# A change to a kernel

A Trainium2 kernel in Tile. Each change is traced through the code before it is run; then its result is given, and at the end why.

## The inputs

From the reference program:

~~~python
D_MODEL = 1024
BATCH = 1
SEQ = 2048
DEPTH = 1
GRID_W = 64
CTX_LEN = 256
CHUNK = 64
GLA_HEADS = 4
GLA_DK = 64
GLA_DV = 128
GLA_GATE_RANK = 16
GLA_GATE_TAU = 16.0
RET_HEADS = 4
RET_DK = 128
RET_DV = 128
RET_GAMMA_EXP0 = 5
ROPE_BASE = 10000.0
N_EXPERTS = 16
EC_CAPACITY_FACTOR = 2
EXPERT_FF = 1408
N_ADA = 6
EPS = 1e-6
GLA_QK = GLA_HEADS * GLA_DK
GLA_V = GLA_HEADS * GLA_DV
RET_QK = RET_HEADS * RET_DK
RET_V = RET_HEADS * RET_DV
MIX_WIDTH = GLA_V + RET_V
IN_WIDTHS = (GLA_QK, GLA_QK, GLA_V, 2 * GLA_GATE_RANK, GLA_V, RET_QK, RET_QK, RET_V, RET_V)
IN_WIDTH = sum(IN_WIDTHS)
IN_SPLIT_POINTS = tuple(int(p) for p in np.cumsum(IN_WIDTHS)[:-1])
kernel_name = 'hybrid_gla_retention_ec_moe_dit_block'
F32 = jnp.float32
_drawn_inputs = setup_inputs
def setup_inputs(seed: int = 0) -> dict:
    key = jax.random.key(seed)
    ks = jax.random.split(key, 24)
    n = lambda k, shape, s: jax.random.normal(k, shape, F32) * s
    logit0 = jnp.asarray(np.log(2.0 ** (RET_GAMMA_EXP0 + np.arange(RET_HEADS)) - 1.0), F32)
    return {
        'x': n(ks[0], (BATCH, SEQ, D_MODEL), 1.0),
        'c': n(ks[1], (BATCH, D_MODEL), 1.0),
        'ctx': n(ks[2], (BATCH, CTX_LEN, D_MODEL), 1.0),
        'c_ctx': n(ks[3], (D_MODEL,), 1.0),
        'w_ada': n(ks[4], (DEPTH, D_MODEL, N_ADA * D_MODEL), 0.02),
        'b_ada': n(ks[5], (DEPTH, N_ADA * D_MODEL), 0.02),
        'norm1_w': 1.0 + n(ks[6], (DEPTH, D_MODEL), 0.02),
        'w_in': n(ks[7], (DEPTH, D_MODEL, IN_WIDTH), D_MODEL ** -0.5),
        'gla_gate_w': n(ks[8], (DEPTH, 2, GLA_GATE_RANK, GLA_QK), GLA_GATE_RANK ** -0.5),
        'gla_gate_b': n(ks[9], (DEPTH, 2, GLA_QK), 0.1),
        'ret_decay_logit': logit0[None, None, :] + n(ks[10], (DEPTH, 2, RET_HEADS), 0.05),
        'gla_norm_w': 1.0 + n(ks[11], (DEPTH, GLA_V), 0.02),
        'ret_norm_w': 1.0 + n(ks[12], (DEPTH, RET_V), 0.02),
        'w_out': n(ks[13], (DEPTH, MIX_WIDTH, D_MODEL), MIX_WIDTH ** -0.5),
        'norm2_w': 1.0 + n(ks[14], (DEPTH, D_MODEL), 0.02),
        'w_router': n(ks[15], (DEPTH, D_MODEL, N_EXPERTS), D_MODEL ** -0.5),
        'w_exp_gate': n(ks[16], (DEPTH, N_EXPERTS, D_MODEL, EXPERT_FF), D_MODEL ** -0.5),
        'w_exp_up': n(ks[17], (DEPTH, N_EXPERTS, D_MODEL, EXPERT_FF), D_MODEL ** -0.5),
        'w_exp_down': n(ks[18], (DEPTH, N_EXPERTS, EXPERT_FF, D_MODEL), EXPERT_FF ** -0.5),
        'final_norm_w': 1.0 + n(ks[19], (D_MODEL,), 0.02),
    }
def setup_inputs(seed=0):
    import zlib
    import numpy as np
    out = dict(_drawn_inputs(seed))
    spreads = {}
    factors = {'norm1_w': 4.719,
     'gla_gate_b': 5.069,
     'gla_norm_w': 8.0,
     'ret_norm_w': 8.0,
     'norm2_w': 5.996,
     'final_norm_w': 2.841}
    for name, (base, spread) in spreads.items():
        noise = np.random.default_rng([zlib.crc32(name.encode()), seed]).standard_normal(out[name].shape)
        drawn = base * np.exp(spread * noise) if base else spread * noise
        out[name] = jnp.asarray(drawn.astype(out[name].dtype))
    for name, factor in factors.items():
        out[name] = (out[name] * factor).astype(out[name].dtype)
    return out
~~~

## The kernel

This version passes the check below. Parts that the changes do not touch are left out, as marked.

~~~python
import numpy as np
from contextlib import ExitStack
import concourse.bass as bass
import concourse.tile as tile
from concourse import mybir
from concourse._compat import with_exitstack
F32 = mybir.dt.float32
F32R = mybir.dt.float32r
BF16 = mybir.dt.bfloat16
I32 = mybir.dt.int32
U8 = mybir.dt.uint8
AF = mybir.ActivationFunctionType
OP = mybir.AluOpType
PSUM = bass.MemoryType.PSUM
DRAM = bass.MemoryType.DRAM
P = 128
D = 1024
KC = D // P
T = 2048
TC = 256
NT = T // P
NE = 16
CAP = 256
# ... lines 24 to 26 left out
C_GQ, C_GK, C_GV, C_GZ, C_GG, C_RQ, C_RK, C_RV, C_RG = 0, 256, 512, 1024, 1056, 1568, 2080, 2592, 3104
RS = 128 ** -0.5
def host_consts():
# ... lines 30 to 51 left out
    c["row1"] = np.broadcast_to((p + 1).astype(np.float32), (P, P)).copy()
    c["slots"] = np.broadcast_to(np.arange(P, dtype=np.float32), (P, P)).copy()
# ... lines 54 to 56 left out
    t = np.arange(T)
    ang = np.concatenate([(t // 64).astype(np.float32)[:, None] * inv, (t % 64).astype(np.float32)[:, None] * inv], 1)
    c["rope"] = np.concatenate([np.cos(ang), np.sin(ang)], 1).astype(np.float32)
    return c
# ... lines 61 to 67 stand in the diff
    cp = pool(ctx, "cp")
    dr = ctx.enter_context(tc.tile_pool(name="dr", bufs=1, space=DRAM))
    mix = ctx.enter_context(ExitStack())
    ps = pool(mix, "ps", space=PSUM)
    def bank(shape, name, tag, bufs):
        return ps.tile(shape, F32, name=name, tag=tag, bufs=bufs)
    pj = lambda shape, name: bank(shape, name, "pj", 2)
    pa = lambda shape, name: bank(shape, name, "pa", 2)
    pb = lambda shape, name: bank(shape, name, "pb", 1)
    pc = lambda shape, name: bank(shape, name, "pc", 1)
    ptr = lambda shape, name: bank(shape, name, "tr", 2)
    def mm(o, l, r, start, stop):
        PE.matmul(o, l, r, start=start, stop=stop)
    def rsqrt(pl, v, n, tag, add, mul):
        x = pl.tile([P, n], F32, name="rq_x", tag=tag + "x")
        V.tensor_scalar(x, v, mul, add, op0=OP.mult, op1=OP.add)
        y = pl.tile([P, n], F32, name="rq_y", tag=tag + "y")
        z = pl.tile([P, n], F32, name="rq_z", tag=tag + "z")
        V.tensor_scalar(z.bitcast(I32), x.bitcast(I32), 1, None, op0=OP.arith_shift_right)
        V.tensor_scalar(y.bitcast(I32), z.bitcast(I32), -1.0, float(0x5F3759DF), op0=OP.mult, op1=OP.add)
        for _ in range(3):
# ... lines 89 to 93 left out
    def rsqrt_act(pl, x, n, tag):
# ... lines 95 to 97 left out
        S.activation(y, y, AF.Exp, scale=-0.5)
        V.tensor_tensor(z, y, y, op=OP.mult)
        V.tensor_tensor(z, z, x, op=OP.mult)
        V.tensor_scalar(z, z, -0.5, 1.5, op0=OP.mult, op1=OP.add)
        V.tensor_tensor(y, y, z, op=OP.mult)
        return y
    def split(hi, lo, x, copy=S.copy, eng=V):
        ci_ = copy(hi, x)
        return ci_, eng.tensor_tensor(lo, x, hi.bitcast(F32), op=OP.subtract)
    def rows_ap(ap, off, ap_):
        return bass.AP(tensor=ap.tensor, offset=ap.offset + off, ap=ap_)
    ident = cp.tile([P, P], F32)
    SY.dma_start(ident, cst["ident"])
    sc = cp.tile([P, KC, 2], F32)
    gsc = cp.tile([P, KC, 2], F32)
    bsc = cp.tile([P, KC, 2], F32)
# ... lines 114 to 123 left out
    def load_w(src, width, off, pl, scale=None, rp=(rawp, "raw"), **on):
        hi = pl.tile([P, KC, 256], F32R, name="whi")
        lo = pl.tile([P, KC, 256], F32R, name="wlo")
        for k2 in range(2):
            raw = rp[0].tile([P, 4, 256], F32, name="raw", tag=rp[1])
            SY.dma_start(raw, rows_ap(src, k2 * 4 * P * width + off, [[width, P], [P * width, 4], [1, 256]]))
            if scale is not None:
                V.tensor_tensor(raw, raw, scale[:, None, :].to_broadcast([P, 4, 256]), op=OP.mult)
            split(hi[:, 4 * k2:4 * k2 + 4], lo[:, 4 * k2:4 * k2 + 4], raw, **on)
        return hi, lo
    hT_hi = [dr.tile([P, KC, 256], F32, name=f"hThi{b}") for b in range(9)]
    hT_lo = [dr.tile([P, KC, 256], F32, name=f"hTlo{b}") for b in range(9)]
# ... lines 136 to 139 left out
    g_cst = [dr.tile([P, 4, P], F32, name=f"gcst{t}") for t in range(2)]
    r_cst = [dr.tile([P, 4, P], F32, name=f"rcst{t}") for t in range(2)]
    r_qt = [dr.tile([P, 4, P], F32, name=f"rqt{t}") for t in range(NT)]
    r_st = [dr.tile([P, 4, P], F32, name=f"rst{t}") for t in range(NT)]
# ... lines 144 to 165 stand in the diff
    xp = pool(gw, "xp", 2, side="right")
    wz = g1.tile([P, KC, 2, 4, 16], F32R)
    def load_x(b, pl, tag):
        src, r_ = (c_in, 0) if b == 0 else (x_in, (b - 1) * 256)
        xs = []
        for i in range(2):
            xt = pl.tile([P, D], F32, name=f"xt{i}", tag=tag)
            SY.dma_start(xt, src[0, r_ + i * P:r_ + i * P + P, :])
            xs.append(xt)
        return xs
    with ExitStack() as ph:
# ... lines 177 to 184 left out
        pr = ptr([P, 512], "prow")
        PE.transpose(pr[:, :r0], rows[:r0], ident[:r0, :r0])
        cols = a1.tile([P, 64], F32)
        S.copy(cols[:, :r0], pr[:, :r0])
        si = S.activation(sc.rearrange("p k s -> p s k"), cols[:, 0:16].rearrange("p (s k) -> p s k", s=2), AF.Silu)
        with tc.issue_after(si.ins):
            S.preload_act_table_set("natural_log_exp_and_others")
        s4 = a1.tile([P, KC, 2, 2], F32R)
        split(s4[:, :, 0], s4[:, :, 1], sc)
        pm = [pj([P, 512], f"pmod{n}") for n in range(2)] + [pa([P, 512], f"pmod{n + 2}") for n in range(2)]
        ada = []
        held = ExitStack()
        for kc in range(KC):
            if kc == KC - 2:
                with tc.issue_after(ada[-1].ins):
                    xs0 = load_x(0, xp, "xt")
            for m in range(2):
                wt = ad.tile([P, D], F32, name="ada")
                ada.append(SY.dma_start(wt, rows_ap(w_ada, kc * P * 6 * D + m * D, [[6 * D, P], [1, D]])))
                whi = ah.tile([P, D], F32R, name="adahi")
                wlo = ah.tile([P, D], F32R, name="adalo")
                split(whi, wlo, wt)
                for n in range(2):
                    for w_ in (whi, wlo):
                        PE.matmul(pm[2 * m + n][0:4], s4[:, kc].rearrange("p a b -> p (a b)"), w_[:, 512 * n:512 * n + 512],
                                  start=(kc == 0 and w_ is whi), stop=(kc == KC - 1 and w_ is wlo))
        held.enter_context(tc.issue_after(ada[-1].ins))
        mr2 = a1.tile([4, 4, 512], F32)
        for n in range(4):
            (S.copy if n % 2 else V.tensor_copy)(mr2[:, n], pm[n][0:4])
        pmt = ptr([P, 16, 2, 2], "pmt")
        mr2f = mr2.rearrange("p a b -> p (a b)")
        for j in range(16):
            PE.transpose(pmt[:, j].rearrange("p a b -> p (a b)"), mr2f[:, j * P:j * P + P], ident[:4, :4])
# ... lines 219 to 223 left out
        gi = V.tensor_tensor(gsc, gsc, cols[:, 16:24, None].to_broadcast([P, KC, 2]), op=OP.mult)
        held.enter_context(tc.issue_after(gi.ins))
        SY.dma_start(pcols, cst["pcols"])
        V.tensor_scalar(nsgn, sgn, -1.0, None, op0=OP.mult)
        wk = load_w(w_in, 3616, C_GK, W1, rp=(ad, "ada"), eng=Q)
        wz_raw = ad.tile([P, KC, 32], F32, name="wz_raw", tag="ada")
        wz_i = SY.dma_start(wz_raw, rows_ap(w_in, C_GZ, [[3616, P], [P * 3616, KC], [1, 32]]))
        wz_r = wz_raw.rearrange("p k (d r) -> p k d r", d=2)
        for n in range(3):
            S.copy(wz[:, :, :, n], wz_r)
        Q.tensor_tensor(wz[:, :, :, 3], wz_r, wz[:, :, :, 0].bitcast(F32), op=OP.subtract)
        wv = [load_w(w_in, 3616, C_GV + 256 * i, W1, rp=(ad, "ada"), copy=V.tensor_copy, eng=Q) for i in range(2)]
        wq = load_w(w_in, 3616, C_GQ, W1, rp=(ad, "ada"), copy=V.tensor_copy, eng=Q)
    with gw:
        gl = pool(gw, "gl", 2)
        g2 = pool(gw, "g2")
        gk = pool(gw, "gk", 2)
        hph = pool(gw, "hph", 2)
# ... lines 242 to 248 stand in the diff
        w2_lo = rawp.tile([66, 2, 256], F32R, name="w2_lo", tag="raw")
        ggw, ggb = a["gla_gate_w"], a["gla_gate_b"]
        for n in range(4):
            SY.dma_start(w2_raw[16 * n:16 * n + 16], rows_ap(ggw, 0, [[256, 16], [16 * 256, 2], [1, 256]]))
        SY.dma_start(w2_raw[64:66], rows_ap(ggb, 0, [[0, 2], [256, 2], [1, 256]]))
        split(w2, w2_lo, w2_raw, copy=V.tensor_copy, eng=Q)
# ... lines 255 to 259 left out
        for n0, n1 in ((0, 4), (4, 6)):
            lmf = gl.tile([P, 4, P], F32, name="lmf", tag="dd", bufs=3)
            SY.dma_start(lmf[:, :n1 - n0], cst["lmask"][:, n0 * P:n1 * P].rearrange("p (a b) -> p a b", b=P))
            V.tensor_copy(lmask[:, n0:n1], lmf[:, :n1 - n0])
        az = [g2.tile([P, 4, P], F32, name=f"az{l}") for l in range(7)]
        for t_ in az:
# ... lines 266 to 274 left out
        hs, blk, chk, last = {}, {}, {}, {}
        def H(b, xs=None):
            si = 1 if b == 0 else 0
            r = {}
            def load():
                r["x"] = xs or load_x(b, xp, "xt")
                r["hi"] = hph.tile([P, KC, 256], F32R, name="hhi")
                r["lo"] = hpl.tile([P, KC, 256], F32R, name="hlo")
                ss = gx.tile([P, 2], F32, name="ss")
                for i in range(2):
                    sq = gx.tile([P, D], BF16, name="sq", tag="ht")
                    S.activation(sq, r["x"][i], AF.Square, accum_out=ss[:, i:i + 1])
                V.tensor_scalar(ss, ss, 1.0 / D, EPS, op0=OP.mult, op1=OP.add)
                rs = rsqrt_act(gx, ss, 2, "xr")
                for i in range(2):
                    V.tensor_scalar(r["x"][i], r["x"][i], rs[:, i:i + 1], None, op0=OP.mult)
            def part(k2):
                def f():
                    pt = (pa if b <= 2 and k2 >= 2 else ptr)([P, 2, 256], "pt")
                    ht = gx.tile([P, 2, 256], F32, name="ht")
                    for k in range(2):
                        kc = 2 * k2 + k
                        for i in range(2):
                            PE.transpose(pt[:, k, i * P:i * P + P], r["x"][i][:, kc * P:kc * P + P], ident)
                    for k in range(2):
                        kc = 2 * k2 + k
                        g_, b_ = gsc[:, kc, si:si + 1], bsc[:, kc, si:si + 1]
                        if b > 2 or k2 % 2 == 0:
                            S.activation(ht[:, k], pt[:, k], AF.Identity, scale=g_, bias=b_)
                        else:
                            V.tensor_scalar(ht[:, k], pt[:, k], g_, b_, op0=OP.mult, op1=OP.add)
                    split(r["hi"][:, 2 * k2:2 * k2 + 2], r["lo"][:, 2 * k2:2 * k2 + 2], ht)
                return f
            def store():
                SY.dma_start(hT_hi[b], r["hi"].bitcast(F32))
                SY.dma_start(hT_lo[b], r["lo"].bitcast(F32))
# ... lines 311 to 348 stand in the diff
            sl = slice(i * P, i * P + P)
            def gates():
                pg = pb([P, 512], "pg")
                for d in range(2):
                    mm(pg[:, 256 * d:256 * d + 256], zt[:, d, sl], w2[:, d], True, True)
                la = gp.tile([P, 512], F32, name="la", bufs=1)
                ab = gp.tile([P, 512], F32, name="ab", bufs=1)
                S.activation(ab, pg, AF.Abs)
                S.activation(ab, ab, AF.Exp, scale=-1.0)
# ... lines 358 to 360 left out
            def sums():
                pcs = pb([P, 2, 2, P], "pcs")
                for d in range(2):
                    for n in range(2):
                        mm(pcs[:, d, n], r["la"][:, 256 * d + P * n:256 * d + P * n + P], tri[:, d], True, True)
                c = ga.tile([P, 4, P], F32, name="cc", bufs=4)
                c2_ = c.rearrange("p (n h) t -> p n h t", h=2)
                for d in range(2):
                    for h in range(2):
                        (S.copy if d else V.tensor_copy)(c2_[64 * d:64 * d + 64, :, h], pcs[64 * h:64 * h + 64, d])
                chk[ci, "c"] = c
                et = gp.tile([P, 4], F32, name="et")
                V.tensor_copy(et[0:64], c[0:64, :, P - 1])
                last["v"] = V.tensor_scalar(et[64:128], c[64:128, :, 0], -1.0, None, op0=OP.mult)
                if t >= 0:
                    eet = eall[:, t]
                else:
                    eet = cp.tile([P, 4], F32, name=f"ebctx{ci}")
                    g_ctxb.append(eet)
                last["s"] = S.activation(eet, et, AF.Exp)
# ... lines 381 to 394 stand in the diff
                old, new = gst[cur[0]], gst[1 - cur[0]]
                cur[0] = 1 - cur[0]
                S.copy(old[64:128], pi[64:128])
                if t >= 0:
                    SY.dma_start(g_st[t], old)
                else:
                    SY.dma_start(g_cst[ci][64:128], old[64:128])
                for hd in range(4):
                    V.scalar_tensor_tensor(new[0:64, hd], old[0:64, hd], r["eet"][0:64, hd:hd + 1], pi[0:64, hd],
                                           op0=OP.mult, op1=OP.add)
# ... lines 405 to 420 stand in the diff
                        r["st"] = gl.tile([P, 4, P], F32, name="st")
                    st = r["st"]
                    dd = gl.tile([P, 4, P], F32, name="dd", bufs=3)
# ... lines 424 to 454 stand in the diff
                    if l == 0:
                        S.copy(st, pscr)
                    else:
                        V.copy_predicated(st, lmask[:, l - 1, None, :].to_broadcast([P, 4, P]), pscr)
                return f
            def fin():
                po = pc([P, 4, P], "po")
                for hd in range(4):
                    mm(po[:, hd], r["st"][:, hd], chk[ci, "v"][:, hd], True, True)
                ot = gl.tile([P, 4, P], F32, name="ot", bufs=1)
# ... lines 465 to 489 stand in the diff
            xl = cp.tile([P, 8], F32)
            SY.dma_start(xl, rows_ap(a["ret_decay_logit"], 0, [[0, P], [1, 8]]))
            tt = cp.tile([P, 8], F32)
# ... lines 493 to 496 left out
            S.activation(tt, tt, AF.Exp, scale=-1.0)
# ... lines 498 to 508 left out
            S.activation(g128, lg, AF.Exp, scale=128.0)
            vsc = cp.tile([P, 4, 2], F32)
            S.activation(vsc[:, :, 0], lg[:, 0:4], AF.Exp, scale=pcols[:, 1:2])
# ... lines 512 to 526 stand in the diff
            SY.dma_start(dbg["qe"], g_qe[0])
            SY.dma_start(dbg["st"][:64], g_st[1][0:64])
            SY.dma_start(dbg["st"][64:], g_st[1][64:128])
            return
# ... lines 531 to 533 left out
    hq = pool(rbx, "hq", 2, side="right")
    rb1 = pool(rbx, "rb1", side="right")
    rb = pool(rbx, "rb", 2, side="right")
    def load_h(ci):
        hi = hq.tile([P, KC, P], F32R, name="hhi")
        lo = hq.tile([P, KC, P], F32R, name="hlo")
        c = slice(ci % 2 * P, ci % 2 * P + P)
        SY.dma_start(hi.bitcast(F32), hT_hi[ci // 2][:, :, c])
        SY.dma_start(lo.bitcast(F32), hT_lo[ci // 2][:, :, c])
        return hi, lo
    nrow = rb1.tile([P, 2, P], F32)
    rB = {}
    def ret_back_init(s_):
        SY.dma_start(nrow, rows_ap(a["ret_norm_w"], 256 * s_, [[0, P], [P, 2], [1, P]]))
        ibs = []
        for ci in range(2):
            ib = rb.tile([P, 2, P], F32, name="rib", tag="rib")
            SY.dma_start(ib, r_cst[ci][:, 2 * s_:2 * s_ + 2])
            ibs.append(ib)
        w = rb.tile([P, 2, P], F32, name="rW")
        for hh in range(2):
            V.scalar_tensor_tensor(w[:, hh], ibs[1][:, hh], g128[:, 4 + 2 * s_ + hh:5 + 2 * s_ + hh], ibs[0][:, hh],
                                   op0=OP.mult, op1=OP.add)
        rB[s_, NT - 1] = w
    def ret_back(s_, t, op_):
        w = rB.pop((s_, t))
        qt = rb.tile([P, 2, P], F32, name="bqt")
        SY.dma_start(qt, r_qt[t][:, 2 * s_:2 * s_ + 2])
        SY.dma_start(op_.rearrange("p a b -> p (a b)"), o_part[t][:, 512 + 256 * s_:768 + 256 * s_])
        po = pc([P, 2, P], "bpo")
        for hh in range(2):
            mm(po[:, hh], qt[:, hh], w[:, hh], True, True)
        if t > 0:
            ib = rb.tile([P, 2, P], F32, name="rib", tag="rib")
            SY.dma_start(ib, r_st[t][:, 2 * s_:2 * s_ + 2])
            w2_ = rb.tile([P, 2, P], F32, name="rW")
            for hh in range(2):
                V.scalar_tensor_tensor(w2_[:, hh], w[:, hh], g128[:, 4 + 2 * s_ + hh:5 + 2 * s_ + hh], ib[:, hh],
                                       op0=OP.mult, op1=OP.add)
            rB[s_, t - 1] = w2_
        st6 = rb.tile([P, 2, 6], F32, name="bst")
        mv = rb.tile([P, 2, 2], F32, name="bmv")
        for hh in range(2):
            V.scalar_tensor_tensor(op_[:, hh], po[:, hh], qbs[:, 2 * s_ + hh:2 * s_ + hh + 1], op_[:, hh],
                                   op0=OP.mult, op1=OP.add)
            V.bn_stats(st6[:, hh], op_[:, hh])
            V.bn_aggr(mv[:, hh], st6[:, hh])
        rs = rsqrt(rb, mv[:, :, 1], 2, "br", EPS, 1.0)
        for hh in range(2):
            V.tensor_scalar(op_[:, hh], op_[:, hh], mv[:, hh, 0:1], rs[:, hh:hh + 1], op0=OP.subtract, op1=OP.mult)
        Q.tensor_tensor(op_, op_, nrow, op=OP.mult)
# ... lines 585 to 589 left out
    with ExitStack() as rw:
# ... lines 591 to 594 left out
        gb = pool(gbs, "gb", 2, side="right")
# ... lines 596 to 600 left out
        def factors():
# ... lines 602 to 604 left out
            for hd in range(4):
                S.activation(gf[:, hd], row1, AF.Exp, scale=lg[:, hd:hd + 1])
                e2 = gb.tile([P, 2, P], F32, name="e2", tag="gqe")
                S.activation(e2[:, 0], relf[:, 0], AF.Exp, scale=lg[:, hd:hd + 1])
                S.activation(e2[:, 1], relf[:, 1], AF.Exp, scale=lg[:, 4 + hd:5 + hd])
# ... lines 610 to 624 left out
        def gla_back(t):
            w = gW.pop(t)
            SY.dma_start(w[0:64], g_st[t][0:64])
            qe = gb.tile([P, 4, P], F32, name="gqe")
            SY.dma_start(qe, g_qe[t])
# ... lines 630 to 632 left out
            for hd in range(4):
                mm(po[:, hd], qe[:, hd], w[:, hd], True, True)
# ... lines 635 to 654 left out
        def ret_proj(s_, ci, h, ws):
            t, t0 = ci - 2, 0
            wv_, wk_, wq_ = ws
            r = {}
            pv = pj([P, 2, P], "rpv")
            proj(pv.rearrange("p a b -> p (a b)"), wv_, h, t0)
            vs = ra.tile([P, 2, 2, P], F32, name="vs")
            for hh in range(2):
                for f in range(2):
                    r["act"] = S.mul(vs[:, hh, f], pv[:, hh], vsc[:, 2 * s_ + hh, f:f + 1])
            pq = pj([P, 2, 2, P], "rpq")
            if t >= 0:
                v = ra.tile([P, 2, P], F32, name="rv")
                S.copy(v, pv)
                r["v"] = v
            proj(pq[:, 1].rearrange("p a b -> p (a b)"), wk_, h, t0)
            if t >= 0:
                proj(pq[:, 0].rearrange("p a b -> p (a b)"), wq_, h, t0)
            qk = ra.tile([P, 4, P], F32, name="qk")
            if t < 0:
                S.copy(qk[:, 2:4], pq[:, 1])
            else:
# ... lines 677 to 680 left out
                pq8 = pq.rearrange("p a b (c d) -> p (a b c) d", c=2)
                V.tensor_tensor(t1, pq8, rope[:, 0:1].to_broadcast([P, 8, 64]), op=OP.mult)
                V.tensor_tensor(t2, pq8, rope[:, 1:2].to_broadcast([P, 8, 64]), op=OP.mult)
                qk8 = qk.rearrange("p a (c d) -> p a c d", c=2)
# ... lines 685 to 688 left out
            r["vs"], r["qk"] = vs, qk
            return r
        def ret_att(s_, ci, r):
            t = ci - 2
            vs, qk = r["vs"], r["qk"]
            pi = pb([P, 2, 2, P], "rpi")
            for hh in range(2):
                mm(pi[:, hh].rearrange("p a b -> p (a b)"), qk[:, 2 + hh], vs[:, hh].rearrange("p a b -> p (a b)"), True, True)
# ... lines 697 to 701 left out
            S.copy(bi, pi[:, :, 1])
            SY.dma_start((r_cst[ci] if t < 0 else r_st[t])[:, 2 * s_:2 * s_ + 2], bi)
            if t >= 0:
                pt = ptr([P, 4, P], "rpt")
                for n in range(4):
                    PE.transpose(pt[:, n], qk[:, n], ident)
                qkT = rl.tile([P, 4, P], F32, name="qkT")
                S.copy(qkT, pt)
                SY.dma_start(r_qt[t][:, 2 * s_:2 * s_ + 2], qkT[:, 0:2])
                qf = rl.tile([P, 2, P], F32, name="rqf")
                Q.tensor_tensor(qf, qkT[:, 0:2], gf[:, 2 * s_:2 * s_ + 2], op=OP.mult)
                pS = pa([P, 2, P], "rps")
                for hh in range(2):
                    mm(pS[:, hh], qkT[:, 2 + hh], qkT[:, hh], True, True)
                sT = rl.tile([P, 2, P], F32, name="rsT")
                V.tensor_tensor(sT, pS, dt[:, 2 * s_:2 * s_ + 2], op=OP.mult)
                po = pa([P, 2, P], "rpo")
                for hh in range(2):
                    mm(po[:, hh], qf[:, hh], old[:, hh], True, False)
                    mm(po[:, hh], sT[:, hh], r["v"][:, hh], False, True)
                ot = rl.tile([P, 2, P], F32, name="rot")
                S.copy(ot, po)
                SY.dma_start(o_part[t][:, 512 + 256 * s_:768 + 256 * s_], ot.rearrange("p a b -> p (a b)"))
            for hh in range(2):
                V.scalar_tensor_tensor(new[:, hh], old[:, hh], g128[:, 2 * s_ + hh:2 * s_ + hh + 1], pi[:, hh, 0],
# ... lines 727 to 729 left out
        def mod_rows(g):
            acc = rl.tile([P, 256], F32, name="macc", bufs=1)
            for k2 in range(2):
                raw = rawp.tile([P, 4, 256], F32, name="raw")
                SY.dma_start(raw, rows_ap(w_ada, k2 * 4 * P * 6 * D + 2 * D + 256 * g, [[6 * D, P], [P * 6 * D, 4], [1, 256]]))
                for k in range(4):
                    kc = 4 * k2 + k
                    if kc == 0:
                        V.tensor_scalar(acc, raw[:, k], sc[:, kc, 0:1], None, op0=OP.mult)
                    else:
                        V.scalar_tensor_tensor(acc, raw[:, k], sc[:, kc, 0:1], acc, op0=OP.mult, op1=OP.add)
            pm_ = ptr([P, 256], "pmr")
# ... lines 742 to 752 left out
        for s_ in range(2):
            for ci in range(18):
                r = ret_proj(s_, ci, load_h(ci), ws[s_])
                if s_ == 0 and ci == 1:
                    with tc.issue_after(r["act"].ins):
                        factors()
                if pend is not None:
                    ret_att(*pend)
                pend = (s_, ci, r)
                if s_ == 0 and ci == 1:
                    gla_back_init()
                if s_ == 0 and ci >= 2:
                    gla_back(NT + 1 - ci)
                if s_ == 1 and ci == 1:
                    ret_back_init(0)
                if s_ == 1 and ci >= 2:
                    t = NT + 1 - ci
                    SY.dma_start(o_nrm[t][:, 512:768], ret_back(0, t, rl.tile([P, 2, P], F32, name="bop")))
                if s_ == 0 and ci in (4, 6, 8):
                    o, pl = {4: (C_RV, W1), 6: (C_RK, Wb), 8: (C_RQ, Wb)}[ci]
                    with tc.issue_after(r["act"].ins):
                        ws[1].append(load_w(w_in, 3616, o + 256, pl))
                if s_ == 1 and ci in (2, 4, 6):
                    wg.append(load_w(w_in, 3616, {2: C_GG, 4: C_GG + 256, 6: C_RG}[ci], W1))
                if s_ == 0 and ci >= 10:
                    mod_rows(ci - 10)
                if s_ == 1 and 1 <= ci < 9:
                    mod_rows(ci + 7)
                if s_ == 1 and ci == 0:
                    gbs.close()
                    W2b = pool(rbx, "w2b", side="right")
                if s_ == 1 and ci in (10, 12):
# ... lines 785 to 796 left out
    with ExitStack() as ew:
# ... lines 798 to 807 left out
        wr = rawp.tile([P, KC, 2, NE], F32R, name="wr", tag="m2", bufs=1)
        wr_raw = rawp.tile([P, KC, NE], F32, name="wr_raw", tag="raw")
# ... lines 810 to 816 left out
        def e_gates(t):
            hi, lo = load_h(t + 2)
            for g in range(2):
                pg = pj([P, 512], "epg")
                for n in range(2):
                    proj(pg[:, 256 * n:256 * n + 256], wg[2 * g + n], (hi, lo), 0)
# ... lines 823 to 825 left out
                if t == 0 and g == 1:
                    with tc.issue_after(si.ins):
# ... lines 828 to 830 left out
        def e_trans(t):
            on = gt[t]
            ohi = eo.tile([P, KC, P], F32R, name="ohi", bufs=1)
            olo = eo.tile([P, KC, P], F32R, name="olo", bufs=1)
            for g in range(2):
                pt = ptr([P, 4, P], "ept")
                for k in range(4):
                    PE.transpose(pt[:, k], on[:, (4 * g + k) * P:(4 * g + k + 1) * P], ident)
# ... lines 839 to 842 left out
        def e_out(t):
# ... lines 844 to 846 left out
            for g in range(2):
                po = pa([P, 512], "epo")
                for n in range(2):
                    proj(po[:, 256 * n:256 * n + 256], wo[2 * g + n], (ohi, olo), 0)
# ... lines 851 to 860 left out
            else:
# ... lines 862 to 865 left out
                with ExitStack() as hold:
                    for g in range(2):
                        c = slice(512 * g, 512 * g + 512)
                        V.scalar_tensor_tensor(h2[:, c], xr[:, c], rs, m4[:, c], op0=OP.mult, op1=OP.mult)
                        hi = V.tensor_tensor(h2[:, c], h2[:, c], m3[:, c], op=OP.add)
# ... lines 871 to 874 left out
        def e_route(t):
# ... lines 876 to 888 left out
            w_ = lambda k: wr[:, k].rearrange("p a b -> p (a b)")
# ... lines 890 to 927 left out
    pairs = {}
# ... lines 929 to 939 left out
    def cast_e(raws):
        res = []
        for n, raw in zip("gud", raws):
            hi = wx.tile([P, D] if n == "d" else [P, KC, P], F32R, name="hi" + n, bufs=3)
# ... lines 944 to 946 left out
    def rest_e(raws, his):
        res = []
        for n, raw, hi in zip("gud", raws, his):
            lo = wx.tile([P, D] if n == "d" else [P, KC, P], F32R, name="lo" + n, bufs=3)
# ... lines 951 to 981 left out
    Q.tensor_scalar(offb, offq[0], 1.0, None, op0=OP.add)
# ... lines 983 to 989 left out
        V.tensor_reduce(mx, af, axis=X, op=OP.max)
        V.tensor_tensor(af, af, mb, op=OP.subtract)
        ei = S.activation(af, af, AF.Exp)
        V.tensor_reduce(mx, af, axis=X, op=OP.add)
        V.reciprocal(mx, mx)
        V.tensor_tensor(af, af, mb, op=OP.mult)
    def halves(src, n, name):
        ib = rt.tile([P, n], I32, name=name + "i")
        hv = rt.tile([P, n], F32, name=name + "h")
        lv = rt.tile([P, n], F32, name=name + "l")
        V.tensor_scalar(ib, src, 15, None, op0=OP.arith_shift_right)
        V.tensor_copy(hv, ib)
        V.tensor_scalar(ib, src, 0x7FFF, None, op0=OP.bitwise_and)
        V.tensor_scalar(lv, ib, 1.0, None, op0=OP.add)
# ... lines 1004 to 1007 left out
        V.scalar_tensor_tensor(y, hv, top, lv, op0=OP.is_equal, op1=OP.mult)
        V.tensor_scalar(z, hv, top, 65536.0, op0=OP.is_gt, op1=OP.mult)
        V.tensor_tensor(y, y, z, op=OP.max)
# ... lines 1011 to 1015 left out
    def route_one(e, dst):
# ... lines 1017 to 1022 left out
        def round_(r):
            def f():
                step = float(1 << (10 - 5 * r))
                cand = g["cand"]
                pn = ptr([P, 31], "pn")
                if e == 0:
                    for h in range(2):
                        ge = rt.tile([P, NT // 2, 31], BF16, name="s_geh", tag="s_ge", bufs=2)
                        v = g["v"][:, h * (NT // 2):(h + 1) * (NT // 2)]
                        V.tensor_tensor(ge, v[:, :, None].to_broadcast([P, NT // 2, 31]),
                                        cand[:, None, :].to_broadcast([P, NT // 2, 31]), op=OP.is_ge)
                        for t in range(NT // 2):
                            mm(pn, one, ge[:, t], h == 0 and t == 0, h == 1 and t == NT // 2 - 1)
                else:
                    ge = rt.tile([P, 31, NT], BF16, name="s_ge", bufs=2)
                    V.tensor_tensor(ge, g["v"][:, None, :].to_broadcast([P, 31, NT]),
                                    cand[:, :, None].to_broadcast([P, 31, NT]), op=OP.is_ge)
                    cs = rt.tile([P, 31], BF16, name="s_cs", bufs=2)
                    with nc.allow_low_precision(reason="counts up to 16 are exact in bfloat16"):
                        V.tensor_reduce(cs, ge, axis=X, op=OP.add)
                    mm(pn, one, cs, True, True)
                if r < 2:
                    nc_ = rt.tile([P, 31], F32, name="s_cand", bufs=2)
                    V.tensor_scalar(nc_, offq[r + 1], g["base"], None, op0=OP.add)
                n = rt.tile([P, 1], F32, name="s_n", bufs=2)
                jn = rt.tile([P, 31], F32, name="s_jn", bufs=2)
                V.tensor_scalar(jn, pn, float(CAP), 0.0, op0=OP.is_ge, op1=OP.add, accum_out=n)
                if r < 2:
                    V.scalar_tensor_tensor(nc_, n.to_broadcast([P, 31]), step, nc_, op0=OP.mult, op1=OP.add)
                    g["cand"] = nc_
                nb = rt.tile([P, 1], F32, name="s_base", bufs=2)
                V.scalar_tensor_tensor(nb, n, step, g["base"], op0=OP.mult, op1=OP.add)
                g["base"] = nb
# ... lines 1056 to 1081 left out
    def parts(es):
        a_, x_ = aff[:, :, es], aux[:, :, es]
# ... lines 1084 to 1091 left out
    def route_all():
# ... lines 1093 to 1101 left out
        def round_(r):
            def f():
                step = float(4 ** (7 - r))
                cand = rt.tile([P, 3], F32, name="gcand", bufs=2)
                for j in range(3):
                    Q.tensor_scalar(cand[:, j:j + 1], g["base"], (j + 1) * step, None, op0=OP.add)
                cs = rt.tile([P, 3], F32, name="gcs", bufs=2)
                for j in range(3):
                    jk = rt.tile([P, 2 * P], BF16, name="gjk", bufs=2)
                    V.tensor_scalar(jk, g["v"], cand[:, j:j + 1], 0.0, op0=OP.is_ge, op1=OP.add, accum_out=cs[:, j:j + 1])
                pn = ptr([P, 3], "gpn")
                mm(pn, same, cs, True, True)
                n = rt.tile([P, 1], F32, name="gn", bufs=2)
                jn = rt.tile([P, 3], F32, name="gjn", bufs=2)
                V.tensor_scalar(jn, pn, float(CAP), 0.0, op0=OP.is_ge, op1=OP.add, accum_out=n)
                nb = rt.tile([P, 1], F32, name="gbase", bufs=2)
                V.scalar_tensor_tensor(nb, n, step, g["base"], op0=OP.mult, op1=OP.add)
                g["base"] = nb
# ... lines 1120 to 1126 left out
        def fin():
# ... lines 1128 to 1187 left out
    def lists(e, oh, am):
# ... lines 1189 to 1200 left out
        return Q.indirect_dma_start(out=dst, out_offset=None, in_=src[:, :],
                                    in_offset=bass.IndirectOffsetOnAxis(ap=idx[:, hf:hf + 1], axis=0))
    def gather(idx, first=False):
        hi = xa.tile([P, KC, CAP], F32R, name="xhi")
        lo = xa.tile([P, KC, CAP], F32R, name="xlo")
# ... lines 1206 to 1212 left out
        for k2 in range(KC // 2):
# ... lines 1214 to 1222 left out
    def expert(e, x, side):
        py = [ps.tile([P, 512], F32, name=f"py{n}", tag=f"py{n}", bufs=1) for n in range(4)]
        def down(f, wd, hh, qs=(0, 1, 2, 3)):
# ... lines 1226 to 1233 left out
        for f in range(NF):
# ... lines 1235 to 1243 left out
            hi_, _ = split(hhi, hlo, sa)
# ... lines 1245 to 1259 left out
    def final_tiles(n):
# ... lines 1261 to 1267 left out
        for i in range(4):
            x_ = ts[i // 2][:, i % 2]
# ... lines 1270 to 1273 left out
        for i in range(4):
            x_ = ts[i // 2][:, i % 2]
# ... lines 1276 to 1290 left out
    for e in range(NE):
        def side(f, e=e):
# ... lines 1293 to 1300 left out
            if e + 1 < NE and f == (6 if e < 2 else 5):
                with tc.high_priority() if e < 2 else ExitStack():
                    i_, g_, _ = lists(e + 1, *nxt["oh"])
# ... lines 1304 to 1314 left out
        py = expert(e, x, side)
# ... lines 1316 to 1326 left out
    for hf in range(2):
# ... lines 1328 to 1335 left out
        s1 = xa.tile([P, 1], F32, name="ls1")
# ... lines 1337 to 1339 left out
        V.scalar_tensor_tensor(y, y, rs, fw, op0=OP.mult, op1=OP.mult)
        Q.indirect_dma_start(out=out[0], out_offset=bass.IndirectOffsetOnAxis(ap=idx[:, hf:hf + 1], axis=0),
                             in_=y, in_offset=None)
# ... lines 1343 to 1349 left out
def kernel(**inputs):
# ... lines 1351 to 1353 left out
    arrays, ins, consts = {}, {}, {}
    for name in _INS:
        v = np.ascontiguousarray(inputs[name])
        arrays[f"in_{name}_dram"] = v
        ins[name] = nc.dram_tensor(f"in_{name}_dram", v.shape, mybir.dt.from_np(v.dtype), kind="ExternalInput").ap()
    for name, v in host_consts().items():
        arrays[f"const_{name}_dram"] = v
        consts[name] = nc.dram_tensor(f"const_{name}_dram", v.shape, mybir.dt.from_np(v.dtype), kind="ExternalInput").ap()
# ... lines 1362 to 1367 left out
~~~

## The check

Each version is built for the chip and then run in the instruction-level simulator with its race detector on. The run must end, and the outputs must be finite and agree with the reference within bounds. A version can fail by a data race, a semaphore race, a deadlock, NaN or inf, wrong values, a read of memory that it has not written, or a refusal by the build. The simulator fills memory that was never written with NaN and refuses most reads of bytes that still belong to an earlier tile. Tile gives a tile its slot at its first write; tiles of one tag take their slots in the order in which the code first writes them, while other ready work may be reordered; a deadlock over slots is found when the kernel is built.

## Change 1, to the kernel above

~~~diff
--- before.py
+++ after.py
@@ -61,7 +61,17 @@
 def kernel_body(ctx, tc, a, cst, out, dbg=None, stop=None):
     nc = tc.nc
     dbg = dbg or {}
-    V, S, Q, PE, SY = nc.vector, nc.scalar, nc.gpsimd, nc.tensor, nc.sync
+    V, S, Q, SY = nc.vector, nc.scalar, nc.gpsimd, nc.sync
+    pe_last = [None]
+    class PE:
+        @staticmethod
+        def matmul(*a_, **k_):
+            pe_last[0] = nc.tensor.matmul(*a_, **k_)
+            return pe_last[0]
+        @staticmethod
+        def transpose(*a_, **k_):
+            pe_last[0] = nc.tensor.transpose(*a_, **k_)
+            return pe_last[0]
     X = mybir.AxisListType.X
     def pool(st, name, bufs=1, **kw):
         return st.enter_context(tc.tile_pool(name=name, bufs=bufs, reuse_waits="tile", **kw))
@@ -144,22 +154,22 @@
     mod_row = dr.tile([1, 4 * D], F32)
     xbuf = dr.tile([T, D], F32)
     h2buf = dr.tile([T, D], F32)
-    def acc3(o, pairs):
-        n = 0
-        for kc in range(KC):
+    def acc3(o, pairs, ks=range(KC)):
+        n = ks[0] * len(pairs)
+        for kc in ks:
             for l, r in pairs:
                 PE.matmul(o, l(kc), r(kc), start=(n == 0), stop=(n == KC * len(pairs) - 1))
                 n += 1
-    def projT(o, w, c0, n, h):
+    def projT(o, w, c0, n, h, ks=range(KC)):
         (whi, wlo), (hi, lo) = w, h
         acc3(o, [(lambda k: whi[:, k, c0:c0 + n], lambda k: hi[:, k]),
                  (lambda k: whi[:, k, c0:c0 + n], lambda k: lo[:, k]),
-                 (lambda k: wlo[:, k, c0:c0 + n], lambda k: hi[:, k])])
-    def proj(o, w, h, t0):
+                 (lambda k: wlo[:, k, c0:c0 + n], lambda k: hi[:, k])], ks)
+    def proj(o, w, h, t0, ks=range(KC)):
         (whi, wlo), (hi, lo) = w, h
         acc3(o, [(lambda k: hi[:, k, t0:t0 + P], lambda k: whi[:, k]),
                  (lambda k: hi[:, k, t0:t0 + P], lambda k: wlo[:, k]),
-                 (lambda k: lo[:, k, t0:t0 + P], lambda k: whi[:, k])])
+                 (lambda k: lo[:, k, t0:t0 + P], lambda k: whi[:, k])], ks)
     gw = ctx.enter_context(ExitStack())
     g1 = pool(gw, "g1", side="right")
     gx = pool(gw, "gx", 2, side="right")
@@ -242,7 +252,6 @@
         hpl = pool(gw, "hpl", 2)
         gp = pool(gw, "gp", 2)
         ga = pool(gw, "ga", 2)
-        xs1 = load_x(1, ga, "q2")
         w2 = g1.tile([66, 2, 256], F32R)
         w2_raw = rawp.tile([66, 2, 256], F32, name="w2_raw", tag="raw")
         held.enter_context(tc.issue_after(wz_i.ins))
@@ -311,38 +320,53 @@
                 hs[b] = (r["hi"], r["lo"])
             return [load] + [part(k2) for k2 in range(KC // 2)] + [store]
         def PJ(b):
+            KH = (range(0, KC // 2), range(KC // 2, KC))
             def qk(w, name, scale, pr_):
-                def f():
-                    if pr_ == 0:
-                        blk[b, name] = (gk if name == "k2" else ga).tile([P, 4, 256], F32, name=name)
-                    dst = blk[b, name]
-                    pq = pj([P, 256], "p" + name)
-                    projT(pq, w, pr_ * P, P, hs[b])
+                r = {}
+                def f(ks):
+                    if (b, "kq") not in blk:
+                        blk[b, "kq"] = gk.tile([P, 2, 2, 4, P], F32, name="kq")
+                    if ks[0] == 0:
+                        r["pq"] = pj([P, 256], "p" + name)
+                    dst, pq = blk[b, "kq"], r["pq"]
+                    projT(pq, w, pr_ * P, P, hs[b], ks)
+                    if ks[0] == 0:
+                        return
+                    s0, s1 = (0, 1) if name == "k2" else (1, 0)
                     for hh in range(2):
-                        i = pq[hh * 64:hh * 64 + 64]
-                        S.mul(dst[0:64, 2 * pr_ + hh], i, scale)
-                        V.tensor_scalar(dst[64:128, 2 * pr_ + hh], i, scale, None, op0=OP.mult)
-                return f
-            def z():
+                        i = pq[hh * 64:hh * 64 + 64].rearrange("p (c t) -> p c t", c=2)
+                        S.mul(dst[0:64, :, s0, 2 * pr_ + hh], i, scale)
+                        V.tensor_scalar(dst[64:128, :, s1, 2 * pr_ + hh], i, scale, None, op0=OP.mult)
+                return [lambda ks=ks: f(ks) for ks in KH]
+            rz = {}
+            def z(ks):
                 hi, lo = hs[b]
                 w_ = lambda k: wz[:, k].rearrange("p a b c -> p (a b c)")
-                pz = ptr([P, 256], "pz")
-                acc3(pz, [(w_, lambda k: hi[:, k]), (w_, lambda k: lo[:, k])])
+                if ks[0] == 0:
+                    rz["pz"] = ptr([P, 256], "pz")
+                pz = rz["pz"]
+                acc3(pz, [(w_, lambda k: hi[:, k]), (w_, lambda k: lo[:, k])], ks)
+                if ks[0] == 0:
+                    return
                 for d in range(2):
                     S.copy(zt[0:64, d], pz[64 * d:64 * d + 64])
                 for d in range(2):
                     V.tensor_tensor(zt[32:48, d], pz[64 * d + 32:64 * d + 48], zt[32:48, d].bitcast(F32), op=OP.subtract)
             def vv(i):
-                def f():
-                    pv = pj([P, 2, 256], "pv")
-                    for n in range(2):
-                        proj(pv[:, n], wv[n], hs[b], i * P)
-                    v = ga.tile([P, 4, P], F32, name="v", bufs=4)
-                    S.copy(v, pv.rearrange("p a (b c) -> p (a b) c", b=2))
-                    chk[2 * b + i, "v"] = v
-                return f
-            return ([qk(wk, "k2", 1.0, n) for n in range(2)] + ([qk(wq, "q2", 0.125, n) for n in range(2)] if b else []),
-                    [z], [vv(0), vv(1)])
+                r = {}
+                def f(n, ks):
+                    if n == 0 and ks[0] == 0:
+                        r["pv"] = pj([P, 2, 256], "pv")
+                    pv = r["pv"]
+                    proj(pv[:, n], wv[n], hs[b], i * P, ks)
+                    if n == 1 and ks[0]:
+                        v = ga.tile([P, 4, P], F32, name="v")
+                        S.copy(v, pv.rearrange("p a (b c) -> p (a b) c", b=2))
+                        chk[2 * b + i, "v"] = v
+                return [lambda n=n, ks=ks: f(n, ks) for n in range(2) for ks in KH]
+            return (qk(wk, "k2", 1.0, 0) + qk(wk, "k2", 1.0, 1)
+                    + (qk(wq, "q2", 0.125, 0) + qk(wq, "q2", 0.125, 1) if b else []),
+                    [lambda ks=ks: z(ks) for ks in KH], vv(0) + vv(1))
         def PRO(ci):
             t, b, i = ci - 2, ci // 2, ci % 2
             r = {}
@@ -381,14 +405,18 @@
                 ke = gp.tile([P, 4, P], F32, name="ke", tag="ke")
                 for hd in range(4):
                     S.activation(ke[:, hd], c[:, hd], AF.Exp, scale=nsgn, bias=et[:, hd:hd + 1])
-                V.tensor_tensor(ke, ke, blk[b, "k2"][:, :, sl], op=OP.mult)
+                kq = blk[b, "kq"]
+                V.tensor_tensor(ke[0:64], ke[0:64], kq[0:64, i, 0], op=OP.mult)
+                Q.tensor_tensor(ke[64:128], ke[64:128], kq[64:128, i, 1], op=OP.mult)
                 r["ke"], r["eet"] = ke, eet
-            def state():
+            def turn():
                 pkt = ptr([P, 4, P], "pkt")
                 for hd in range(4):
                     PE.transpose(pkt[:, hd], r["ke"][:, hd], ident)
-                kd = gp.tile([P, 4, P], F32, name="kd", tag="ke")
-                S.copy(kd, pkt)
+                r["kd"] = gp.tile([P, 4, P], F32, name="kd", tag="ke")
+                S.copy(r["kd"], pkt)
+            def state():
+                kd = r["kd"]
                 pi = pc([P, 4, P], "pi")
                 for hd in range(4):
                     mm(pi[:, hd], kd[:, hd], chk[ci, "v"][:, hd], True, True)
@@ -405,16 +433,24 @@
             def query():
                 qe = gp.tile([P, 4, P], F32, name="qe", bufs=1)
                 S.activation(qe, chk[ci, "c"], AF.Exp, scale=sgn)
-                V.tensor_tensor(qe, qe, blk[b, "q2"][:, :, sl], op=OP.mult)
+                kq = blk[b, "kq"]
+                V.tensor_tensor(qe[0:64], qe[0:64], kq[0:64, i, 1], op=OP.mult)
+                Q.tensor_tensor(qe[64:128], qe[64:128], kq[64:128, i, 0], op=OP.mult)
                 SY.dma_start(g_qe[t], qe)
-            return [gates, sums, state] + ([query] if t >= 0 else [])
+            return {"G": gates, "C": sums, "T": turn, "I": state, "Q": query}
+        def halves_of(x, h):
+            f = x if len(x.shape) == 3 else None
+            m = 4 * P // (2 * h)
+            a = x.ap
+            step = h if f is not None else h + 4 * P
+            return bass.AP(tensor=x.tensor, offset=x.offset, ap=[a[0], [step, 2], [2 * h, m], [1, h]])
         def LV(ci):
             t, b, i = ci - 2, ci // 2, ci % 2
             sl = slice(i * P, i * P + P)
             r = {}
             def level(l):
                 def f():
-                    k2, q2, c = blk[b, "k2"][:, :, sl], blk[b, "q2"][:, :, sl], chk[ci, "c"]
+                    kq, c = blk[b, "kq"][:, i], chk[ci, "c"]
                     h = 64 >> l
                     nb = P // (2 * h)
                     if l == 0:
@@ -424,31 +460,28 @@
                     bq = gl.tile([P, 4, P], F32, name="bq", bufs=3)
                     c4 = c.rearrange("p a (n x) -> p (a n) x", n=nb)
                     d4 = dd.rearrange("p a (n x) -> p (a n) x", n=nb)
-                    a5 = az[l].rearrange("p a (n x) -> p a n x", n=nb)
-                    d5 = dd.rearrange("p a (n x) -> p a n x", n=nb)
-                    b5 = bq.rearrange("p a (n x) -> p a n x", n=nb)
-                    k5 = k2.rearrange("p a (n x) -> p a n x", n=nb)
-                    q5 = q2.rearrange("p a (n x) -> p a n x", n=nb)
                     F_, B_, lo_, up_ = slice(0, 64), slice(64, 128), slice(0, h), slice(h, 2 * h)
-                    v5 = lambda x_, p_, s_: x_[p_, :, 0, s_] if nb == 1 else x_[p_, :, :, s_]
+                    v4 = lambda x_, p_, s_: x_.rearrange("p a (n x) -> p (a n) x", n=nb)[p_, :, s_]
                     if h > 1:
                         ref = c4[:, :, h - 1:h]
                         Q.tensor_tensor(d4[:, :, h:], c4[:, :, h:], ref.to_broadcast([P, 4 * nb, h]), op=OP.subtract)
                         Q.tensor_tensor(d4[:, :, :h], ref.to_broadcast([P, 4 * nb, h]), c4[:, :, :h], op=OP.subtract)
                         S.activation(dd, dd, AF.Exp)
-                        V.tensor_tensor(v5(a5, F_, lo_), v5(d5, F_, lo_), v5(k5, F_, lo_), op=OP.mult)
-                        Q.tensor_tensor(v5(a5, B_, up_), v5(d5, B_, up_), v5(k5, B_, up_), op=OP.mult)
-                        V.tensor_tensor(bq, dd, q2, op=OP.mult)
+                        V.tensor_tensor(halves_of(bq, h), halves_of(dd, h), halves_of(kq, h), op=OP.mult)
+                        S.copy(v4(az[l], F_, lo_), v4(bq, F_, lo_))
+                        Q.tensor_copy(v4(az[l], B_, up_), v4(bq, B_, up_))
                     else:
+                        kf, qf, kb, qb = kq[F_, 0], kq[F_, 1], kq[B_, 1], kq[B_, 0]
                         Q.tensor_tensor(d4[:, :, 0:1], c4[:, :, 1:2], c4[:, :, 0:1], op=OP.subtract)
                         S.activation(d4[:, :, 1:2], d4[:, :, 0:1], AF.Exp)
-                        S.mul(a5[F_, :, :, lo_], k5[F_, :, :, lo_], 2.0)
-                        S.mul(a5[B_, :, :, up_], k5[B_, :, :, up_], 2.0)
-                        S.copy(b5[F_, :, :, lo_], q5[F_, :, :, lo_])
-                        S.copy(b5[B_, :, :, up_], q5[B_, :, :, up_])
+                        w4 = lambda x_, s_: x_.rearrange("p a (n x) -> p (a n) x", n=nb)[:, :, s_]
+                        S.mul(v4(az[l], F_, lo_), w4(kf, lo_), 2.0)
+                        S.mul(v4(az[l], B_, up_), w4(kb, up_), 2.0)
+                        S.copy(v4(bq, F_, lo_), w4(qf, lo_))
+                        S.copy(v4(bq, B_, up_), w4(qb, up_))
                         V.tensor_scalar(d4[:, :, 1:2], d4[:, :, 1:2], 0.5, None, op0=OP.mult)
-                        V.tensor_tensor(b5[F_, :, :, up_], d5[F_, :, :, up_], q5[F_, :, :, up_], op=OP.mult)
-                        V.tensor_tensor(b5[B_, :, :, lo_], d5[B_, :, :, up_], q5[B_, :, :, lo_], op=OP.mult)
+                        V.tensor_tensor(v4(bq, F_, up_), v4(dd, F_, up_), w4(qf, up_), op=OP.mult)
+                        V.tensor_tensor(v4(bq, B_, lo_), v4(dd, B_, up_), w4(qb, lo_), op=OP.mult)
                     pscr = pa([P, 4, P], "pscr")
                     for hd in range(4):
                         mm(pscr[:, hd], az[l][:, hd], bq[:, hd], True, True)
@@ -465,25 +498,30 @@
                 S.copy(ot, po)
                 SY.dma_start(o_part[t][:, 0:512], ot.rearrange("p a b -> p (a b)"))
             return [level(l) for l in range(7)] + [fin]
-        def run(steps):
+        def run(*steps):
             for f in steps:
-                f()
+                with tc.issue_after(pe_last[0].ins):
+                    f()
         nblk = 3 if stop == "gla" else 9
         ws0 = []
         def early_w(o):
             with tc.high_priority():
                 ws0.append(load_w(w_in, 3616, o, W1, eng=Q))
-        def merge(*lists):
-            keyed = [((i + 0.5) / len(l), n, f) for n, l in enumerate(lists) for i, f in enumerate(l)]
-            return [f for _, _, f in sorted(keyed, key=lambda x: x[:2])]
-        run(H(0, xs0))
-        p0, p1 = PJ(0), PJ(1)
-        run(p0[0] + p0[1] + p0[2])
-        run(H(1, xs1))
-        run(PRO(0) + PRO(1))
-        run(p1[0] + p1[1] + p1[2])
-        run(H(2))
-        run(PRO(2))
+        pj_, pro = {}, {}
+        def start_block(b):
+            pj_[b] = PJ(b)
+            for ci in (2 * b, 2 * b + 1):
+                pro[ci] = PRO(ci)
+        start_block(0)
+        start_block(1)
+        K0, Z0, V0 = pj_[0]
+        K1, Z1, _ = pj_[1]
+        h1 = H(1)
+        for f in H(0, xs0):
+            f()
+        run(*Z0, *K0, h1[0], pro[0]["G"], *V0[:2], h1[1], pro[0]["C"], *V0[2:4], h1[2], pro[1]["G"], *V0[4:6],
+            h1[3], pro[0]["T"], pro[1]["C"], *V0[6:], h1[4], h1[5], pro[0]["I"], *Z1, *K1[:2], pro[1]["T"], *K1[2:4],
+            pro[2]["G"], pro[1]["I"], *K1[4:6], pro[2]["C"], *K1[6:], pro[2]["Q"])
         with tc.issue_after(last["s"].ins), tc.issue_after(last["v"].ins):
             g128 = cp.tile([P, 8], F32)
             qbs = cp.tile([P, 4], F32)
@@ -512,15 +550,33 @@
             S.activation(vsc[:, :, 1], lg[:, 4:8], AF.Exp, scale=pcols[:, 2:3])
             V.tensor_scalar(vsc, vsc, RS, None, op0=OP.mult)
             S.activation(qbs, lg[:, 4:8], AF.Exp, scale=pcols[:, 3:4])
+        none = lambda: None
+        fin = none
         for b in range(1, nblk):
-            pn = PJ(b + 1) if b + 1 < nblk else ([], [], [])
-            run(merge(LV(2 * b), pn[0], PRO(2 * b + 1)))
-            side = []
+            v = pj_[b][2]
+            more = b + 1 < nblk
+            if more:
+                start_block(b + 1)
+                kq, z, h = pj_[b + 1][0], pj_[b + 1][1], H(b + 1)
+                nx = pro[2 * b + 2]
+            else:
+                kq, z, h, nx = [none] * 8, [none] * 2, [none] * 6, {"G": none, "C": none, "Q": none}
+            lv, p0, p1 = LV(2 * b), pro[2 * b], pro[2 * b + 1]
+            h[0]()
+            run(v[0], v[1], fin, lv[0], p1["G"], v[2], p0["T"], lv[1], v[3], p1["C"], p1["Q"], lv[2], v[4], p0["I"],
+                lv[3], h[1], v[5], lv[4], h[2], v[6], lv[5], h[3], v[7], lv[6], h[4], h[5])
+            fin = lv[7]
+            lv = LV(2 * b + 1)
+            run(z[0], z[1], fin, lv[0], kq[0], kq[1], lv[1], p1["T"], kq[2], nx["G"], lv[2], kq[3], p1["I"], lv[3])
             if b == nblk - 2:
-                side = [lambda o=o: early_w(o) for o in (C_RV, C_RK, C_RQ)]
-            run(pn[1])
-            run(merge(LV(2 * b + 1), pn[2], H(b + 2) if b + 2 < nblk else [],
-                      PRO(2 * b + 2) if b + 1 < nblk else [], side))
+                early_w(C_RV)
+            run(kq[4], kq[5], lv[4], nx["C"], kq[6], lv[5], kq[7], nx["Q"], lv[6])
+            if b == nblk - 2:
+                early_w(C_RK)
+            if b == nblk - 1:
+                early_w(C_RQ)
+            fin = lv[7]
+        run(fin)
         if stop == "gla":
             SY.dma_start(dbg["hT"], hT_hi[1])
             SY.dma_start(dbg["op"], o_part[0][:, 0:512])
~~~

### Trace

1. Hunks in diff order.
- `PE` becomes a class that wraps `matmul` and `transpose` and keeps the last result in `pe_last[0]`.
- `acc3`, `projT`, `proj` take `ks`, so a chain may be split in two.
- `xs1 = load_x(1, ga, "q2")` goes.
- `PJ`: tiles `k2` (pool `gk`) and `q2` (`ga`) become one `kq` `[P,2,2,4,P]` in `gk`; steps come in halves; `v` goes from `bufs=4` to the pool's 2.
- `PRO`: `ke` is multiplied in two parts, V and Q; `state` splits into `turn` and `state`; it returns a dict.
- `query` reads `kq`; `halves_of` builds raw APs.
- `LV`: one product fills `bq`, and copies feed `az`.
- `run` orders PE steps; `merge` goes; the schedule is written by hand.

2. Split chains. `n = ks[0] * len(pairs)`: `projT` and `proj` start the second half at 4·3 = 12 and end at 23 = 8·3−1, where `stop` is set. `z` has two pairs: 8 to 15. `start` is set only at n = 0. In `pv`, the n=0 group ends (v[1]) before the n=1 group begins (v[2]). The second group's `start` clears the bits of the whole bank, not the data, per the Trainium skill on PSUM. The first group is complete, so nothing is lost. Does other PE work between the halves touch that bank? `pv` lies in tag `pj`; between v[0] and v[3] stand `fin` (pc), levels (pa), `G` (pb) and `T` (tr). Between kq[2] and kq[3] stand `G` and a level. All are other tiles, so other banks. Closed.

3. `kq` layout. For `k2`, `s0, s1 = (0, 1)`: partitions 0:64 slot 0 is k, 64:128 slot 1 is k. For `q2` the reverse: 0:64 slot 1 and 64:128 slot 0 are q. `dst[0:64, :, s0, 2 * pr_ + hh]` is [64,2,128], and `i` rearranged is [64,2,128] with c the chunk. Readers: `ke[0:64]` with `kq[0:64, i, 0]` is k; `ke[64:128]` with slot 1 is k; `qe` with slots 1 and 0 is q. All agree, and the Q operands are SBUF, legal for GpSimd.

4. Is `kq` complete before each read? List order is k2 pr0, k2 pr1, q2 pr0, q2 pr1, two halves each. `nx["C"]` comes after kq[5], so k is complete at kq[3]. `nx["Q"]` comes after kq[7]. At the start, `*K0` precedes `pro[0]["C"]`; `pro[2]["C"]` follows `K1[4:6]`, and `pro[2]["Q"]` follows all of K1. Block 0 writes no q, and neither "Q" nor `LV` runs for it. Closed.

5. `halves_of`. For `dd` and `bq`, shape [P,4,P], the address is s·h + n·2h + x, m = 512/(2h). At h=64, m=4; at h=2, m=128. Largest index: h + (m−1)2h + h−1 = 511. For `blk[b, "kq"][:, i]`, four dims, step is h+512, so the maximum is 1023 in a 1024-element chunk. Lower half reads slot 0, upper half slot 1. Three free dims per operand; the old `k5`, with head stride 256, also had three. All start at partition 0, so no quadrant mismatch arises on VectorE. Dim 0 is `a[0]`, kept whole. `bq`'s first write covers all 512 elements.

6. Is the arithmetic still right? F: lower `bq` = dd·k, upper = dd·q. B: lower = dd·q, upper = dd·k. Then `az` F lower and B upper are copied from `bq`. Score (s lower, t upper): F gives k·q, while `az` B lower is not written by any level. Score (s upper, t lower): B gives k·q. Entries lower×lower and upper×upper now hold k·k in place of k·q; does one survive? Every such entry of level 0, which is copied whole, lies inside a half of width h and belongs to a finer level; `copy_predicated` with `lmask` overwrites it, down to l=6, and takes from each finer level only what its mask admits. The lines that build the masks and clear `az` are left out. The old `bq = dd*q` left unwanted finite values in the same places, so the final score had to exclude them already. The same exponentials are used, so no new overflow appears.

7. h = 1: `kf, qf, kb, qb` are slots 0, 1 on F and 1, 0 on B: right by step 3. The four `bq` pieces, F lower/upper and B upper/lower, cover it. The product for B lower uses `v4(dd, B_, up_)`, as the removed line did. Merging (a n) is legal on contiguous 512 elements.

8. `v` with two slots. v(2b) is written at v[3] of iteration b and needs v(2b−2) released: its last reader, `fin`, ran in the second run of b−1. v(2b+1) at v[7] needs v(2b−1): its `fin` ran third in the same run. For b=1, slots of v(0), v(1): `pro[0]["I"]` and `pro[1]["I"]` are in the opening run. At the last trip b=8 the order is the same. Readers: `p0["I"]` follows v[3]; `p1["I"]` follows v[7]. Closed.

9. `ke`/`kd`, two slots. Opening: ke0 A, kd0 B, ke1 A after T0 read ke0, kd1 B after I0, ke2 A after T1. Loop: `p0["T"]` takes B after the former I; `p1["C"]` takes A after `p0["T"]`; `p1["T"]` takes B after `p0["I"]`; `nx["C"]` takes A after `p1["T"]`. No step on PE waits for a later PE step. With `issue_after(pe_last[0].ins)` fixing that order, a backward wait would be a deadlock; none here.

10. Other slots. `kq(b+1)` takes `kq(b−1)`, whose levels ended in iteration b−1. `hhi(b+1)` takes `hhi(b−1)`, last read by V steps in the first run of b−1. `zt` is rewritten by z[1] after both G steps of block b; `pro[0]` and `pro[1]` G precede `Z1`. `cc` has four, at most about three live. `la` is single: each G comes after the prior C. `st` two: `fin` of the prior chunk precedes lv[0]. `xt`: block 1 now waits for block 0's tiles, whose transposes precede it. `hs[1]` is set by h1[5] before `Z1`.

11. Early weights: `C_RV` after kq[3] of b=7 (wk's last use), `C_RK` after kq[7] (wq's last), `C_RQ` in b=8 after the last V step (wv). The order in `ws0` remains RV, RK, RQ. W1's slot count is left out; released tiles number enough.

12. Order of state: I0, I1, I2, I3 … alternate as `gst` needs. Space: `kq` 2·8 KiB equals the former k2 plus q2 at 2·4 each; `v` falls by 4 KiB. Last trip: none-lists have 8, 2, 6 entries and the used dict keys exist; `pro[17]` was made by `start_block(8)`.

13. New names: does any printed line use a removed name? `merge`, `blk[..,"k2"]` and `"q2"` have no printed reader left. `halves_of` reads `x.ap`, `x.tensor`, `x.offset`, as `rows_ap` does for its arguments; whether a pool tile exposes them likewise is builder behaviour and is not decided here.

14. Weighing: no fault is found. The riskiest new access is the raw AP product into `bq` reading both `kq` slots; `step = h if f is not None else h + 4 * P` bounds it and picks the right halves, and the `kq` writes of step 4 come before it. The two-slot `v` is next, closed by the place of `fin`. The forecast is that the version passes.

Verdict before the run: it passes the check (chance of passing: 87 in 100).

### Result

The version passed the check.

## Why change 1 passed

A near version read memory that it had not written, or went out of bounds:

~~~text
RuntimeError: Attempt to read data for sbuf tensor kq_949 (id: 145) accessed memory that's potentially conflicting with
  - rows_218 (line 190, id: 15)
  - cols_225 (line 197, id: 16)
  - adalo_393 (line 215, id: 67)
~~~

From that version to this one:

~~~diff
--- before.py
+++ after.py
@@ -438,9 +438,5 @@
                 Q.tensor_tensor(qe[64:128], qe[64:128], kq[64:128, i, 0], op=OP.mult)
                 SY.dma_start(g_qe[t], qe)
-            def both():
-                sums()
-                if t >= 0:
-                    query()
-            return {"G": gates, "C": both, "T": turn, "I": state}
+            return {"G": gates, "C": sums, "T": turn, "I": state, "Q": query}
         def halves_of(x, h):
             f = x if len(x.shape) == 3 else None
@@ -526,5 +522,5 @@
         run(*Z0, *K0, h1[0], pro[0]["G"], *V0[:2], h1[1], pro[0]["C"], *V0[2:4], h1[2], pro[1]["G"], *V0[4:6],
             h1[3], pro[0]["T"], pro[1]["C"], *V0[6:], h1[4], h1[5], pro[0]["I"], *Z1, *K1[:2], pro[1]["T"], *K1[2:4],
-            pro[2]["G"], pro[1]["I"], *K1[4:6], pro[2]["C"], *K1[6:])
+            pro[2]["G"], pro[1]["I"], *K1[4:6], pro[2]["C"], *K1[6:], pro[2]["Q"])
         with tc.issue_after(last["s"].ins), tc.issue_after(last["v"].ins):
             g128 = cp.tile([P, 8], F32)
@@ -565,8 +561,8 @@
                 nx = pro[2 * b + 2]
             else:
-                kq, z, h, nx = [none] * 8, [none] * 2, [none] * 6, {"G": none, "C": none}
+                kq, z, h, nx = [none] * 8, [none] * 2, [none] * 6, {"G": none, "C": none, "Q": none}
             lv, p0, p1 = LV(2 * b), pro[2 * b], pro[2 * b + 1]
             h[0]()
-            run(v[0], v[1], fin, lv[0], p1["G"], v[2], p0["T"], lv[1], v[3], p1["C"], lv[2], v[4], p0["I"],
+            run(v[0], v[1], fin, lv[0], p1["G"], v[2], p0["T"], lv[1], v[3], p1["C"], p1["Q"], lv[2], v[4], p0["I"],
                 lv[3], h[1], v[5], lv[4], h[2], v[6], lv[5], h[3], v[7], lv[6], h[4], h[5])
             fin = lv[7]
@@ -575,5 +571,5 @@
             if b == nblk - 2:
                 early_w(C_RV)
-            run(kq[4], kq[5], lv[4], nx["C"], kq[6], lv[5], kq[7], lv[6])
+            run(kq[4], kq[5], lv[4], nx["C"], kq[6], lv[5], kq[7], nx["Q"], lv[6])
             if b == nblk - 2:
                 early_w(C_RK)
~~~

The weak place is the q half of `kq`. The steps for `q2` come last: `K1[4:6]` writes the q heads with `pr_` 0, and `K1[6:]` those with `pr_` 1. `query` multiplies by all four heads of `kq[0:64, i, 1]` and `kq[64:128, i, 0]`. In this version `pro[2]["Q"]` stands after `*K1[6:]`, and in the loop `nx["Q"]` stands after `kq[7]`. `sums` reads only k, which is complete by `kq[3]`, so it may stay at `nx["C"]`.

The near version ran `query` inside `both`, under the key `"C"`, hence after `K1[4:6]` or `kq[5]`, with heads 2 and 3 of q not yet written. Tile can order a read only after writes already issued. The message names a read of `kq_949` over bytes that `rows_218`, `cols_225` and `adalo_393` had held. The read is likely block 1's in the opening run: block 0 runs no `query`, and the three named are set-up tiles.

The deciding rule, that most reads of bytes still belonging to an earlier tile are refused, comes from the description of the check, and the message shows it for this read; the order comes from the code.

On a chip. No chip run of this version is shown, and a pass in the simulator leaves that open.

The trace in hindsight. The forecast was right. Step 4 decided it: it counted the eight half steps, put k complete at kq[3], and set `nx["Q"]` after kq[7] and `pro[2]["Q"]` after all of K1, which is the very order the near version broke. One remark in step 13 is false: the printed `rows_ap` reads only `tensor` and `offset` of its argument and takes the pattern as `ap_`, so it gave no example of reading `ap`; the verdict did not rest on that. Recounted: 512 and 1024 elements in step 5, slots in steps 8 and 9, 16 KiB for `kq` and 4 KiB less for `v` in step 12. Step 6 left mask building and the clearing of `az` unseen, step 11 guessed that W1 had slots enough, and step 13 left open whether a pool tile offers `ap` and `offset`; the pass settles these three for the build and the simulator.

To carry over. When one tile is filled by several steps of a hand-written schedule, list which step writes each part and check that every reader of the whole tile is issued after the last of them.
